# A change to a kernel

A Trainium2 kernel in Tile for eight cores. Each change is traced through the code before it is run; then its result is given, and at the end why.

## The inputs

From the reference program:

~~~python
D_MODEL = 1024
BATCH = 1
SEQ = 256
DEPTH = 1
N_HEADS_ATTN = 8
HEAD_DIM = 64
ATTN_WIDTH = N_HEADS_ATTN * HEAD_DIM
MOBA_BLOCK = 256
MOBA_TOPK = 3
Q_CHUNK = 32
ROPE_THETA = 500000.0
ROT_DIM = HEAD_DIM // 4
CONV_WIDTH = 512
CONV_K = 3
N_BRANCH = 2
IN_COLS = 3 * ATTN_WIDTH + 3 * CONV_WIDTH + N_BRANCH * D_MODEL
N_GROUPS = 4
EXPERTS_PER_GROUP = 8
N_EXPERTS = N_GROUPS * EXPERTS_PER_GROUP
TOPK_IN_GROUP = 2
D_EXPERT = 512
MOE_BLOCK = 128
N_MOD = 6
EPS = 1e-6
kernel_name = "hybrid_moba_shortconv_hmoe_block"
_drawn_inputs = setup_float32
def setup_float32(seed: int = 0) -> dict:
    key = jax.random.key(0)
    ks = jax.random.split(key, 24)
    L, D = DEPTH, D_MODEL
    f32 = jnp.float32
    nrm = lambda k, shape, s: jax.random.normal(k, shape, f32) * s
    return {
        "x": nrm(ks[0], (BATCH, SEQ, D), 1.0),
        "c": nrm(ks[1], (BATCH, D), 1.0),
        "w_ada": nrm(ks[2], (L, D, N_MOD * D), 0.5 * D ** -0.5),
        "b_ada": nrm(ks[3], (L, N_MOD * D), 0.02),
        "g_norm1": 1.0 + nrm(ks[4], (L, D), 0.02),
        "g_norm2": 1.0 + nrm(ks[5], (L, D), 0.02),
        "w_in": nrm(ks[6], (L, D, IN_COLS), D ** -0.5),
        "g_q": 1.0 + nrm(ks[7], (L, HEAD_DIM), 0.02),
        "g_k": 1.0 + nrm(ks[8], (L, HEAD_DIM), 0.02),
        "conv_w": nrm(ks[9], (L, CONV_K, CONV_WIDTH), CONV_K ** -0.5),
        "conv_b": nrm(ks[10], (L, CONV_WIDTH), 0.02),
        "w_pa": nrm(ks[11], (L, ATTN_WIDTH, D), ATTN_WIDTH ** -0.5),
        "w_pb": nrm(ks[12], (L, CONV_WIDTH, D), CONV_WIDTH ** -0.5),
        "w_o": nrm(ks[13], (L, D, D), D ** -0.5),
        "w_rg": nrm(ks[14], (L, D, N_GROUPS), D ** -0.5),
        "b_rg": nrm(ks[15], (L, N_GROUPS), 0.01),
        "w_re": nrm(ks[16], (L, D, N_EXPERTS), D ** -0.5),
        "b_re": nrm(ks[17], (L, N_EXPERTS), 0.01),
        "w1": nrm(ks[18], (L, N_EXPERTS, D, D_EXPERT), D ** -0.5),
        "w3": nrm(ks[19], (L, N_EXPERTS, D, D_EXPERT), D ** -0.5),
        "w2": nrm(ks[20], (L, N_EXPERTS, D_EXPERT, D), D_EXPERT ** -0.5),
    }
def setup_float32(seed=0):
    import zlib
    import numpy as np
    out = dict(_drawn_inputs(seed))
    spreads = {}
    factors = {'g_norm1': 5.427,
     'g_norm2': 27.151,
     'g_q': 64.0,
     'g_k': 64.0,
     'conv_b': 54.474,
     'b_rg': 200.0,
     'b_re': 64.0}
    for name, (base, spread) in spreads.items():
        noise = np.random.default_rng([zlib.crc32(name.encode()), seed]).standard_normal(out[name].shape)
        drawn = base * np.exp(spread * noise) if base else spread * noise
        out[name] = __import__('jax').numpy.asarray(drawn.astype(out[name].dtype))
    for name, factor in factors.items():
        out[name] = (out[name] * factor).astype(out[name].dtype)
    return out
def setup_inputs():
    return {k: jnp.asarray(v).astype(jnp.bfloat16) for k, v in setup_float32(0).items()}
~~~

## The kernel

This version passes the check below. Parts that the changes do not touch are left out, as marked.

~~~python
import numpy as np
import concourse.bass as bass
import concourse.tile as tile
from concourse import mybir
ALL = ("core_a", "core_b", "hbm")
BF = mybir.dt.bfloat16
F16 = mybir.dt.float16
F32 = mybir.dt.float32
I32 = mybir.dt.int32
AF = mybir.ActivationFunctionType
ALU = mybir.AluOpType
AX = mybir.AxisListType
EPS = 1e-6
CAP = 32
PIECES = ((0, 512), (512, 256), (768, 256))
WIN = 6
ET = mybir.EngineType
ENGINES = (ET.Pool, ET.Activation, ET.PE, ET.DVE, ET.SP)
GROUPS = [list(range(8))]
def input_shard_spec():
    return {
        "w_ada": (None, None, ALL),
# ... lines 23 to 33 left out
    }
def _const_tables():
    p = np.arange(128)
    pos = np.arange(256, dtype=np.float32)
    inv = (np.float32(500000.0) ** (-np.arange(0, 16, 2, dtype=np.float32) / np.float32(16))).astype(np.float32)
    ang = pos[:, None] * inv[None, :]
    cos, sin = np.cos(ang).astype(np.float32), np.sin(ang).astype(np.float32)
    both = np.concatenate([a.reshape(2, 128, 8).transpose(1, 0, 2).reshape(128, 16) for a in (cos, sin)], axis=1)
    return np.ascontiguousarray(both.astype(np.float32))
def kernel(tc, ins, outs):
# ... lines 44 to 49 left out
    with (tc.sbuf_pool(name="sb", bufs=1) as sb, tc.psum_pool(name="ps", bufs=4) as ps,
          tc.psum_pool(name="ph", bufs=4) as ph):
        def T(shape, dt, name):
            return sb.tile(shape, dt, name=name)
        early = tc.sbuf_pool(name="early", bufs=1)
        early_p = early.__enter__()
        def TE(shape, dt, name):
            return early_p.tile(shape, dt, name=name)
        def P(shape, dt, name):
            return ps.tile(shape, dt, name=name, tag="bank")
        def PH(shape, dt, name):
            return ph.tile(shape, dt, name=name, tag="hold")
        class Ordered:
            def __init__(self, engine):
                self.engine = engine
            def __getattr__(self, name):
                f = getattr(self.engine, name)
                def call(*args, **kwargs):
                    i = f(*args, **kwargs)
                    self.last = tc.keep_in_program_order(i)
                    return i
                return call
        sp = Ordered(nc.sync)
        dma = sp.dma_start
        vec = Ordered(nc.vector)
# ... lines 75 to 77 left out
        mm = pe.matmul
        tr = pe.transpose
        def after(i, j):
            tc.add_manual_dep(i.ins, j.ins.name,
                              mybir.DependencyInfo(mybir.DependencyClass.Sync, mybir.DependencyReason.DATA),
                              reason="order of loads")
        def mask(m, bits):
            vec.tensor_scalar(m.bitcast(I32), m.bitcast(I32), bits, None, op0=ALU.bitwise_and)
        act.preload_act_table_set("natural_log_exp_and_others")
# ... lines 87 to 91 left out
        win = TE([128, 8, 640], BF, "win")
        win_v = ins["w_in"][0].rearrange("(k p) c -> p k c", p=128)
        grow = T([1, 128], BF, "grow")
        crow = T([4, 64], BF, "crow")
        con = T([128, table.shape[1]], F32, "con")
        wro = T([128, 36], BF, "wro")
        wr = T([128, 8, 36], BF, "wr")
        def load_win64(j):
            return dma(out=win[:, :, 64 * j:64 * j + 64], in_=win_v[:, :, bass.ds(pid * 64 + 512 * j, 64)])
        def load_wada(i):
            return dma(out=wada[:, 2 * i:2 * i + 2, :], in_=wada_v[:, 2 * i:2 * i + 2, :])
        dma(out=xt[:, 0, :], in_=ins["x"][0, 0:128, :])
        dma(out=rows[0:8, :], in_=ins["c"][0].rearrange("(k p) -> k p", p=128))
        dma(out=xt[:, 1, :], in_=ins["x"][0, 128:256, :])
        dma(out=rows[8:14, :], in_=ins["b_ada"][0].rearrange("(k p) -> k p", p=128))
        load_wada(0)
        dma(out=rowsg[0:8, :], in_=ins["g_norm1"][0].rearrange("(k p) -> k p", p=128))
        load_wada(1)
        dma(out=rowsg[8:16, :], in_=ins["g_norm2"][0].rearrange("(k p) -> k p", p=128))
        load_wada(2)
        load_wada(3)
        dma(out=grow[:, 0:64], in_=ins["g_q"][0:1, :])
        dma(out=grow[:, 64:128], in_=ins["g_k"][0:1, :])
        for j in (1, 0, 2, 3):
            load_win64(j)
        dma(out=wro[:, 0:4], in_=ins["w_rg"][0])
        dma(out=wro[:, 4:36], in_=ins["w_re"][0])
        dma(out=crow[0:3, :], in_=ins["conv_w"][0])
        dma(out=crow[3:4, :], in_=ins["conv_b"][0:1, :])
        identf = T([128, 128], F32, "identf")
        identb = T([128, 128], BF, "identb")
# ... lines 123 to 131 left out
        pool.memset(trib[:], 0.0)
        pool.affine_select(out=trib[:], in_=trib[:], compare_op=ALU.is_ge, fill=-1e30, base=0,
                           pattern=[[-1, 128]], channel_multiplier=1)
        UO = T([128, 256], BF, "UO")
        pool.memset(UO[:], 1.0)
        pool.affine_select(out=UO[:, 0:128], in_=UO[:, 0:128], compare_op=ALU.is_ge, fill=0.0, base=0,
                           pattern=[[1, 128]], channel_multiplier=-1)
        onesb = T([128, 128], BF, "onesb")
        pool.memset(onesb[:], 1.0)
        onesf = T([128, 32], F32, "onesf")
        pool.memset(onesf[:], 1.0)
        epsc = T([128, 1], F32, "epsc")
        pool.memset(epsc[:], EPS)
        X = T([32, 32, 32], BF, "X")
        pool.tensor_copy(X[:], identf[0:32, 0:32].unsqueeze(2).to_broadcast([32, 32, 32]))
        u = T([128, 258], F32, "u")
        pool.memset(u[0:64, 0:2], 0.0)
        Wc = T([128, 8, 256], BF, "Wc")
        st = T([128, 6], F32, "st")
        pool.memset(st[:], 0.0)
        kc = T([128, 6], F32, "kc")
        for i, v in enumerate((1.04 * 512, 1.04 * 256, 1.04, 4.16, 1.0, 1.0)):
            pool.memset(kc[:, i:i + 1], v)
        SM = T([6, 8], F32, "SM")
        mod_s = T([128, 6], F32, "mod_s")
        mod = T([128, 8, 6], F32, "mod")
        yab = T([64, 8, 256], F16, "yab")
        YAB = T([128, 8, 256], F16, "YAB")
        YA = YAB[0:64]
        PP = T([128, 4, 8, 128], F16, "PP")
        part = [PP[:, i] for i in range(2)]
        PR = [PP[:, 2 + i] for i in range(2)]
        FR = [T([128, 8, 128], F32, "FR%d" % i) for i in range(2)]
# ... lines 165 to 167 left out
        H2 = T([128, 2, 1024], BF, "H2")
        CW = T([128, 2, 36], F32, "CW")
        X1S = T([128, 2, 128], BF, "X1S")
        NP = range(len(PIECES))
        ys = [T([128, w], BF, "ys%d" % n) for n, (_, w) in enumerate(PIECES)]
        YR = [T([128, 8, w // 8], BF, "YR%d" % n) for n, (_, w) in enumerate(PIECES)]
        os_ = [T([128, 2, w // 8], BF, "os%d" % n) for n, (_, w) in enumerate(PIECES)]
        OA = [T([128, 2, 8, w // 8], BF, "OA%d" % n) for n, (_, w) in enumerate(PIECES)]
        L = slice(0, 64)
        with tc.collective(replica_groups=GROUPS,
                           shared_outs=[t[:] for t in (mod, wr, H2, CW, X1S, *FR, *YR, *OA)] + [YA, SM[:], *PR],
                           sems=16) as cc:
            s_mod, s_w, s_s, s_a, s_p0, s_p1, s_h, s_c, s_x, s_y0, s_y1, s_y2, s_o0, s_o1, s_o2, s_f = cc.sems
            bc = cc.remote_dma_broadcast_einops
            colp = P([128, 14], BF, "colp")
            tr(colp[:], rows[:], identb[0:14, 0:14])
            cols = T([128, 30], F32, "cols")
            vec.tensor_copy(cols[:, 0:14], colp[:])
            th = T([128, 8], F32, "th")
            act.activation(th[:], cols[:, 0:8], AF.Exp, scale=-1.0)
            vec.tensor_scalar(th[:], th[:], 1.0, None, op0=ALU.add)
            vec.reciprocal(th[:], th[:])
# ... lines 190 to 200 left out
            modp = P([128, 6], F32, "modp")
            def modp_mm(k):
                for i in range(6):
                    m = mm(modp[:, i:i + 1], lhsT=wada[:, k, 128 * i:128 * i + 128], rhs=sc[:, k:k + 1],
                           start=(k == 0 and i == 0), stop=(k == 7), skip_group_check=True)
                return m
            def x_tr(t):
                for k in range(8):
                    tr(tp[k // 4][:, k % 4, 128 * t:128 * t + 128], xn[:, t, 128 * k:128 * k + 128], identh[:])
# ... lines 210 to 219 left out
            vec.tensor_add(mod_s[:], modp[:], cols[:, 8:14])
            i1 = bc(mod[:], mod_s[:], remote_sem=s_mod, repeat="R p f -> S p R f")
            iw = bc(wr[:], wro[:], remote_sem=s_w, repeat="R p f -> S p R f")
            after(dma(out=con[:], in_=con_d[:]), gate)
            for j in (5, 4):
                load_win64(j)
            wp = T([64, 8, 256], BF, "wp")
            with tc.If(branch < 4) as cmp:
                nc.sync.dma_start(out=wp[:], in_=ins["w_pa"][0].rearrange("(r p) c -> p r c", p=64))
            with cmp.Else():
                nc.sync.dma_start(out=wp[:], in_=ins["w_pb"][0].rearrange("(r p) c -> p r c", p=64))
            wo = T([128, 2, 8, 128], BF, "wo")
            dma(out=wo[:], in_=ins["w_o"][0].rearrange("(b p) (k c) -> p b k c", p=128, c=128))
            last = [dma(out=win[:, 4 * i:4 * i + 4, 384:640],
                        in_=win_v[:, 4 * i:4 * i + 4, bass.ds(pid * 256 + 3072, 256)]) for i in range(2)]
            brow = T([1, 36], BF, "brow")
            dma(out=brow[:, 0:4], in_=ins["b_rg"][0:1, :])
            dma(out=brow[:, 4:36], in_=ins["b_re"][0:1, :])
            def wload(out_, in_):
                i = dma(out=out_, in_=in_)
                if len(last) >= WIN:
                    after(i, last[-WIN])
                last.append(i)
# ... lines 243 to 264 left out
            xoT = T([128, 8, 32], F32, "xoT")
            act.copy(xoT[:], xoT_p[:])
            colg = P([128, 16], BF, "colg")
            tr(colg[:], rowsg[:], identb[0:16, 0:16])
            vec.tensor_copy(cols[:, 14:30], colg[:])
            grp = P([128, 128], F32, "grp")
            mm(grp[:], lhsT=onesb[0:1, :], rhs=grow[:], start=True, stop=True)
            grb = T([128, 2, 64], F32, "grb")
            act.copy(grb[:], grp[:].rearrange("p (a d) -> p a d", a=2))
            cc.wait_inc(s_mod, i1, acquire=[mod[:]])
            modf = mod[:].rearrange("p r f -> p (r f)")
            A1 = T([128, 8], F32, "A1")
            vec.scalar_tensor_tensor(A1[:], modf[:, 8:16], 1.0, cols[:, 14:22], op0=ALU.add, op1=ALU.mult)
            hT = TE([128, 8, 256], F16, "hT")
            KO = (0, 4, 1, 5, 2, 6, 3, 7)
            for k in KO:
                if k >= 4:
                    act.activation(hT[:, k, :], tp[k // 4][:, k % 4, :], AF.Identity, scale=A1[:, k:k + 1], bias=modf[:, k:k + 1])
                else:
                    vec.tensor_scalar(hT[:, k, :], tp[k // 4][:, k % 4, :], A1[:, k:k + 1], modf[:, k:k + 1],
                                      op0=ALU.mult, op1=ALU.add)
            vec.tensor_reduce(st[:, 4:5], modf[:, 16:24], axis=AX.X, op=ALU.max, apply_absolute_value=True)
            pool.tensor_mul(st[:, 4:5], st[:, 4:5], st[:, 4:5])
            A2 = T([128, 8], F32, "A2")
            vec.scalar_tensor_tensor(A2[:], modf[:, 32:40], 1.0, cols[:, 22:30], op0=ALU.add, op1=ALU.mult)
            qkvp = P([128, 2, 192], F32, "qkvp")
            for k in KO:
                for t in range(2):
                    mm(qkvp[:, t, :], lhsT=hT[:, k, 128 * t:128 * t + 128], rhs=win[:, k, 0:192],
                       start=(k == 0 and t == 0), stop=(k == 7), skip_group_check=True)
            cvx = PH([128, 2, 256], F32, "cvx")
            cvb = PH([128, 256], F32, "cvb")
            for k in range(8):
                for (a_, j) in ((0, 0), (1, 2)):
                    mm(cvx[L, a_, :], lhsT=win[:, k, 192 + 64 * j:256 + 64 * j], rhs=hT[:, k, :],
                       start=(k == 0 and a_ == 0), stop=(k == 7), skip_group_check=True)
            for k in range(8):
                mm(cvb[L], lhsT=win[:, k, 256:320], rhs=hT[:, k, :], start=(k == 0), stop=(k == 7))
            ccp = P([128, 4], BF, "ccp")
            tr(ccp[L, :], crow[:], identb[0:4, 0:4])
            gram = P([128, 2, 128], F32, "gram")
            for c2 in range(2):
                for r in range(8):
                    w = wp[:, r, 128 * c2:128 * c2 + 128]
                    mm(gram[:, 0, :], lhsT=w, rhs=w, start=(c2 == 0 and r == 0), stop=(c2 == 1 and r == 7), skip_group_check=True)
            for c2 in range(2):
                for k in range(8):
                    mm(gram[:, 1, :], lhsT=wo[:, c2, k, :], rhs=wo[:, c2, k, :], start=False, stop=(c2 == 1 and k == 7), skip_group_check=True)
            qk_ps = qkvp[:, :, 0:128].rearrange("p t (a d) -> p t a d", a=2)
            sq = T([128, 2, 2, 64], F32, "sq")
            act.activation(sq[:], qk_ps, AF.Square)
            qg = T([128, 2, 2, 64], F32, "qg")
            vec.tensor_mul(qg[:], qk_ps, grb[:].unsqueeze(1).to_broadcast([128, 2, 2, 64]))
            qss = T([128, 4], F32, "qss")
            vec.tensor_reduce(qss[:], sq[:].rearrange("p t a d -> p (t a) d"), axis=AX.X, op=ALU.add)
            scratch = Wc[:].rearrange("p a b -> p (a b)")[:, 0:256]
            sqs = T([64, 4], F32, "sqs")
            act.activation(scratch[:, 0:128].rearrange("p (t d) -> p t d", t=2), qkvp[:, :, 128:192], AF.Square, accum_out=st[:, 2:3])
            act.activation(scratch[L], cvx[L, 0, :], AF.Square, accum_out=sqs[:, 0:1])
            rq = T([128, 2, 2], F32, "rq")
            rqf = rq[:].rearrange("p t a -> p (t a)")
            act.activation(rqf, qss[:], AF.Ln, scale=1.0 / 64, bias=epsc[:])
            act.activation(rqf, rqf, AF.Exp, scale=-0.5)
            q16 = qg[:].rearrange("p t a d -> p (t a) d")[:, :, 0:16].rearrange("p f (h d) -> p f h d", h=2)
            ra = T([128, 4, 2, 8], F32, "ra")
            rb = T([128, 4, 2, 8], F32, "rb")
            c4v = c4.rearrange("p (f d) -> p f d", f=4).unsqueeze(2).to_broadcast([128, 4, 2, 8])
            s4v = s4.rearrange("p (f d) -> p f d", f=4).unsqueeze(2).to_broadcast([128, 4, 2, 8])
            vec.tensor_mul(ra[:], q16, c4v)
# ... lines 334 to 336 left out
            kr = T([128, 2, 64], F32, "kr")
            vec.tensor_mul(kr[:], qg[:, :, 1, :], rq[:, :, 1:2].to_broadcast([128, 2, 64]))
            rq8 = T([128, 2], F32, "rq8")
            vec.tensor_scalar(rq8[:], rq[:, :, 0], 0.125, None, op0=ALU.mult)
            act.activation(scratch[L], cvx[L, 1, :], AF.Square, accum_out=sqs[:, 1:2])
            act.activation(scratch[L], cvb[L], AF.Square, accum_out=sqs[:, 2:3])
            cc4 = T([128, 4], F32, "cc4")
            vec.tensor_copy(cc4[L], ccp[L])
            vec.tensor_reduce(st[:, 0:2], gram[:], axis=AX.X, op=ALU.max)
            c24 = T([64, 4], F32, "c24")
            pool.tensor_mul(c24[:], cc4[L], cc4[L])
            pool.tensor_add(c24[:, 0:1], c24[:, 0:1], c24[:, 1:2])
            pool.tensor_add(c24[:, 0:1], c24[:, 0:1], c24[:, 2:3])
            pool.tensor_mul(sqs[:, 3:4], sqs[:, 0:1], sqs[:, 1:2])
            pool.tensor_mul(sqs[:, 3:4], sqs[:, 3:4], c24[:, 0:1])
            pool.tensor_add(sqs[:, 3:4], sqs[:, 3:4], c24[:, 3:4])
            pool.tensor_mul(st[L, 3:4], sqs[:, 3:4], sqs[:, 2:3])
            xbs = T([128, 256], F32, "xbs")
            act.copy(xbs[L], cvx[L, 0, :])
            qT_p = P([64, 256], F32, "qT_p")
            kT_p = P([64, 256], F32, "kT_p")
            for t in range(2):
                tr(qT_p[:, 128 * t:128 * t + 128], qg[:, t, 0, :], identf[:])
            for t in range(2):
                tr(kT_p[:, 128 * t:128 * t + 128], kr[:, t, :], identf[:])
            qT = T([64, 256], F32, "qT")
            kT = T([64, 256], F32, "kT")
            act.copy(qT[:], qT_p[:])
            vec.tensor_copy(kT[:], kT_p[:])
            stp = P([6, 128], F32, "stp")
            tr(stp[:], st[:], identf[:])
            smx = T([6, 1], F32, "smx")
            vec.tensor_reduce(smx[:], stp[:], axis=AX.X, op=ALU.max)
            ism = bc(SM[:], smx[:], remote_sem=s_s, repeat="R p f -> S p (R f)")
            scp = P([128, 3, 128], F32, "scp")
            mm(scp[:, 0, :], lhsT=identb[:], rhs=trib[:], start=True, stop=False, skip_group_check=True)
            mm(scp[:, 2, :], lhsT=identb[:], rhs=trib[:], start=False, stop=False, skip_group_check=True)
            mm(scp[:, 0, :], lhsT=qT[:, 0:128], rhs=kT[:, 0:128], start=False, stop=True, skip_group_check=True)
            mm(scp[:, 1:3, :], lhsT=qT[:, 128:256], rhs=kT[:], start=False, stop=True, skip_group_check=True)
            y0 = T([128, 256], F32, "y0")
            vec.tensor_mul(u[L, 2:258], cvx[L, 1, :], xbs[L])
            gtp = PH([128, 2, 256], F32, "gtp")
            for j in (1, 0):
                for k in range(8):
                    mm(gtp[:, j, :], lhsT=win[:, k, 384 + 128 * j:512 + 128 * j], rhs=hT[:, k, :],
                       start=(k == 0 and j == 1), stop=(k == 7), skip_group_check=True)
            cc.wait_inc(s_s, ism, acquire=[SM[:]])
            gmx = T([6, 1], F32, "gmx")
            gm_ = P([128, 6], F32, "gm_")
            early.__exit__(None, None, None)
            late = tc.sbuf_pool(name="late", bufs=1, reuse_waits="tile")
            late_p = late.__enter__()
            W2 = late_p.tile([128, 4, 4, 1024], BF, name="W2")
# ... lines 390 to 404 left out
            pn = T([128, 3, 128], BF, "pn")
            act.activation(pex[:, 0, :], scp[:, 0, :], AF.Exp, scale=rq8[:, 0:1], bias=nmx[:, 0:1], accum_out=den[:, 0:1])
            act.activation(pex[:, 1:3, :], scp[:, 1:3, :], AF.Exp, scale=rq8[:, 1:2], bias=nmx[:, 1:2], accum_out=den[:, 1:2])
            vec.tensor_scalar(y0[L], u[L, 2:258], cc4[L, 2:3], cc4[L, 3:4], op0=ALU.mult, op1=ALU.add)
            vec.scalar_tensor_tensor(y0[L], u[L, 1:257], cc4[L, 1:2], y0[L], op0=ALU.mult, op1=ALU.add)
            vec.scalar_tensor_tensor(y0[L], u[L, 0:256], cc4[L, 0:1], y0[L], op0=ALU.mult, op1=ALU.add)
            vec.reciprocal(den[:], den[:])
            vec.tensor_scalar(pn[:, 0, :], pex[:, 0, :], den[:, 0:1], None, op0=ALU.mult)
            vec.tensor_scalar(pn[:, 1:3, :], pex[:, 1:3, :], den[:, 1:2], None, op0=ALU.mult)
            vec.tensor_reduce(gmx[:], SM[:], axis=AX.X, op=ALU.max)
            mm(gm_[:], lhsT=gmx[:].to_broadcast([6, 128]), rhs=identf[0:6, 0:6], start=True, stop=True)
            gmb = T([128, 6], F32, "gmb")
            sb2 = T([128, 3], F32, "sb2")
            rb2 = T([128, 3], F32, "rb2")
            rys = T([128, 1], F32, "rys")
            pT_p = P([128, 3, 128], BF, "pT_p")
            for b in range(3):
                tr(pT_p[:, b, :], pn[:, b, :], identb[:])
            pT = T([128, 3, 128], BF, "pT")
            vec.tensor_mul(gmb[:], gm_[:], kc[:])
            vec.tensor_add(sb2[:, 0:1], gmb[:, 2:3], gmb[:, 3:4])
            vec.tensor_mul(sb2[:, 1:2], sb2[:, 0:1], gmb[:, 0:1])
            vec.tensor_scalar(sb2[:, 2:3], sb2[:, 1:2], gmb[:, 1:2], gmb[:, 4:5], op0=ALU.mult, op1=ALU.mult)
            vec.tensor_scalar(sb2[:], sb2[:], 1e-30, None, op0=ALU.max)
            vec.tensor_scalar(sb2[:].bitcast(I32), sb2[:].bitcast(I32), 1, 0x7F800000, op0=ALU.logical_shift_right,
                              op1=ALU.bitwise_and)
            vec.reciprocal(rb2[:], sb2[:])
            vec.tensor_scalar(rys[:], rb2[:, 0:1], 2.0 ** -49, None, op0=ALU.mult)
            vec.tensor_copy(pT[:], pT_p[:])
            vec.scalar_tensor_tensor(yab[:, 4], y0[L], rys[L], cvb[L], op0=ALU.mult, op1=ALU.mult)
            act.copy(yab[:, 5], yab[:, 4])
            pool.tensor_copy(yab[:, 6:8], yab[:, 4:5].to_broadcast([64, 2, 256]))
            for i in range(2):
                yap = P([64, 256], F32, "yap")
                mm(yap[:, 0:128], lhsT=vsb[:, 0, :], rhs=pT[:, 0, :], start=True, stop=True)
                mm(yap[:, 128:256], lhsT=vsb[:, 0, :], rhs=pT[:, 1, :], start=True, stop=False)
                mm(yap[:, 128:256], lhsT=vsb[:, 1, :], rhs=pT[:, 2, :], start=False, stop=True)
                yap2 = yap[:].unsqueeze(1).to_broadcast([64, 2, 256])
                if i == 0:
                    act.activation(yab[:, 0:2], yap2, AF.Copy, scale=rys[L])
                else:
                    vec.tensor_scalar(yab[:, 2:4], yap2, rys[L], None, op0=ALU.mult)
            ia = bc(YA, yab[:], remote_sem=s_a, rearrange="R p S f -> S p R f")
            gt = T([128, 2, 256], F32, "gt")
            for j in (1, 0):
                act.activation(gt[:, j], gtp[:, j], AF.Exp, scale=-1.0)
                act.activation(gt[:, j], gt[:, j], AF.Ln, bias=onesf[:, 0:1])
                act.activation(gt[:, j], gt[:, j], AF.Exp, scale=-1.0)
            wrf = T([128, 8, 36], F32, "wrf")
            cc.wait_inc(s_w, iw, acquire=[wr[:]])
            vec.tensor_copy(wrf[:], wr[:])
            browf = T([1, 36], F32, "browf")
            vec.tensor_copy(browf[:], brow[:])
            shb = T([128, 8, 32], F32, "shb")
            vec.tensor_copy(shb[:], modf[:, 24:32].unsqueeze(2).to_broadcast([128, 8, 32]))
            lbp = P([32, 36], F32, "lbp")
            for k in range(8):
                mm(lbp[:], lhsT=shb[:, k, :], rhs=wrf[:, k, :], start=(k == 0), stop=False)
            mm(lbp[:], lhsT=onesf[0:1, :], rhs=browf[:], start=False, stop=True)
            lb = T([32, 36], F32, "lb")
            act.copy(lb[:], lbp[:])
            gs = T([128, 8], F32, "gs")
            rsm = T([128, 1], F32, "rsm")
            xsc = T([128, 1], F32, "xsc")
            vec.tensor_mul(rsm[:], rb2[:, 1:2], sb2[:, 0:1])
            vec.tensor_scalar(gs[:], modf[:, 16:24], sb2[:, 1:2], rb2[:, 2:3], op0=ALU.mult, op1=ALU.mult)
            vec.tensor_scalar(xsc[:], sb2[:, 2:3], 2.0 ** 49, None, op0=ALU.mult)
            cc.wait_inc(s_a, ia, acquire=[YA])
            pa = P([128, 2, 256], F32, "pa")
            m16 = T([128, 2, 256], F16, "m16")
            for c2 in range(2):
                for r in range(8):
                    mm(pa[:, c2, :], lhsT=wp[:, r, 128 * c2:128 * c2 + 128], rhs=YA[:, r, :], start=(r == 0), stop=(r == 7))
                vec.scalar_tensor_tensor(m16[:, c2], pa[:, c2], rsm[:], gt[:, c2], op0=ALU.mult, op1=ALU.mult)
            pps = [PH([128, 2, 256], F32, "pp%d" % g) for g in range(4)]
            for c2 in range(2):
                for k in range(8):
                    mm(pps[k // 2][:, k % 2, :], lhsT=wo[:, c2, k, :], rhs=m16[:, c2], start=(c2 == 0 and k % 2 == 0),
                       stop=(c2 == 1), skip_group_check=True)
            ip = []
            for k in range(8):
# ... lines 486 to 514 left out
            for g in range(2):
                cc.wait_inc((s_p0, s_p1)[g], ip[g], acquire=[PR[g]])
                K = slice(4 * g, 4 * g + 4)
                r4 = T([128, 4, 128], F32, "r4_%d" % g)
# ... lines 519 to 563 left out
            act.copy(x1v[:, :, 64:128].rearrange("p s (a d) -> p s a d", a=2),
                     x1p[:, 512:1024].rearrange("p (a s d) -> p s a d", a=2, s=8))
            cc.wait_inc(s_c, ic, acquire=[CW[:]])
            mask = T([128, 2, 32], BF, "mask")
            vec.tensor_tensor(mask[:], CW[:, :, 0:32], CW[:, :, 33:34].to_broadcast([128, 2, 32]), op=ALU.is_ge)
# ... lines 569 to 600 left out
            vec.tensor_mul(pmT[:], pTp[:], mT[:])
            cc.wait_inc(s_h, ih, acquire=[H2[:]])
            xg = T([128, 8, 128], BF, "xg")
            xgp = [PH([128, 4, 128], F32, "xgp%d" % g) for g in range(2)]
# ... lines 605 to 612 left out
            for i in loads:
                if i.ins.engine in before:
                    tc.add_manual_dep(i.ins, before[i.ins.engine].ins.name,
# ... lines 616 to 650 left out
            sl = late_p.tile([128, 512], F32, name="sl")
# ... lines 652 to 655 left out
            for f2 in range(2):
                F = slice(256 * f2, 256 * f2 + 256)
# ... lines 658 to 667 left out
            s_y, s_o = (s_y0, s_y1, s_y2), (s_o0, s_o1, s_o2)
            def down(n, behind=None):
                c0, w = PIECES[n]
                yp = PH([128, w], F32, "yp%d" % n)
                for f in range(4):
                    for e in range(4):
                        mm(yp[32 * e:32 * e + 32, :], lhsT=hidT[:, f, 32 * e:32 * e + 32],
                           rhs=W2[:, e, f, c0:c0 + w], start=(f == 0), stop=(f == 3))
                vec.tensor_mul(ys[n][:], yp[:], g2r[:, c0:c0 + w])
                if behind is not None:
                    after(pool.tensor_copy(ys[n][:, 0:1], ys[n][:, 0:1]), behind)
                iy[n] = bc(YR[n][:], ys[n][:].rearrange("p (s d) -> p s d", s=8), remote_sem=s_y[n],
                           rearrange="R p S f -> S p R f")
            def combine(n):
                c0, w = PIECES[n]
                cc.wait_inc(s_y[n], iy[n], acquire=[YR[n][:]])
                io = 0
                for h in range(2):
# ... lines 686 to 689 left out
                    io += bc(OA[n][:, h], os_[n][:, h], remote_sem=s_o[n], repeat="R p f -> S p R f")
                cc.wait_inc(s_o[n], io, acquire=[OA[n][:]])
                dma(out=out[0, :, c0:c0 + w].rearrange("(h p) d -> p h d", h=2),
                    in_=OA[n][:].rearrange("p h r d -> p h (r d)"))
            down(0, last[-5])
            for h in range(2):
                ix += bc(X1S[:, h, :], x1t[hq[h], :], remote_sem=s_x, rearrange="R p (S d) -> S (R p) d")
            cc.wait_inc(s_x, ix, acquire=[X1S[:]])
            with tc.If(over > CAP):
                ov = T([128, 2, 4], F32, "ov")
                vec.scalar_tensor_tensor(ov[:], posm[:, :, bass.ds(pid * 4, 4)], float(CAP), exo[:], op0=ALU.is_gt, op1=ALU.mult)
                Hn = H2
                HT = YAB[:].rearrange("p a b -> p (a b)")[:, 0:2048].bitcast(BF).rearrange("p (k t) -> p k t", k=8)
# ... lines 703 to 739 left out
                for h in range(2):
# ... lines 741 to 743 left out
                    fi += bc(FR[h][:], part[:, h], remote_sem=s_f, rearrange="R p S f -> S p R f")
                cc.wait_inc(s_f, fi, acquire=[FR[0][:], FR[1][:]])
                for h in range(2):
                    for r in range(1, 8):
# ... lines 748 to 756 left out
~~~

## The check

Each version is built for the chip and then run in the instruction-level simulator with its race detector on. The run must end, and the outputs must be finite and agree with the reference within bounds. A version can fail by a data race, a semaphore race, a deadlock, NaN or inf, wrong values, a read of memory that it has not written, or a refusal by the build. The simulator fills memory that was never written with NaN and refuses most reads of bytes that still belong to an earlier tile. Tile gives a tile its slot at its first write; tiles of one tag take their slots in the order in which the code first writes them, while other ready work may be reordered; a deadlock over slots is found when the kernel is built. The race detector takes semaphore waits and drains, with what follows from them, as order. Queue order serves between TensorE's matmuls and transposes, except in the row-tile case below; on another engine it does not order a compute instruction's write after an earlier compute instruction's read, whatever the distance. It also counts as data races, when nothing orders them, two engines on one PSUM bank and 32-partition quadrant, reads included; two matmuls from different row tiles of one tiling mode into one bank and quadrant; and two Pool instructions in which different Q7 cores both read or both write the same 16 partitions, the cores being counted from each operand's start partition. A wait on an engine's compute instruction covers its earlier compute instructions. Most reads of SBUF or PSUM bytes last written under another tensor's name are refused, padding included.

## Change 1, to the kernel above

~~~diff
--- before.py
+++ after.py
@@ -138,8 +138,9 @@
                            pattern=[[1, 128]], channel_multiplier=-1)
         onesb = T([128, 128], BF, "onesb")
         pool.memset(onesb[:], 1.0)
-        onesf = T([128, 32], F32, "onesf")
-        pool.memset(onesf[:], 1.0)
+        onesf128 = T([128, 128], F32, "onesf128")
+        pool.memset(onesf128[:], 1.0)
+        onesf = onesf128[:, 0:32]
         epsc = T([128, 1], F32, "epsc")
         pool.memset(epsc[:], EPS)
         X = T([32, 32, 32], BF, "X")
@@ -147,12 +148,12 @@
         u = T([128, 258], F32, "u")
         pool.memset(u[0:64, 0:2], 0.0)
         Wc = T([128, 8, 256], BF, "Wc")
-        st = T([128, 6], F32, "st")
-        pool.memset(st[:], 0.0)
-        kc = T([128, 6], F32, "kc")
-        for i, v in enumerate((1.04 * 512, 1.04 * 256, 1.04, 4.16, 1.0, 1.0)):
-            pool.memset(kc[:, i:i + 1], v)
-        SM = T([6, 8], F32, "SM")
+        st = T([128, 1], F32, "st")
+        gst = T([128, 2], F32, "gst")
+        tiny = T([128, 1], F32, "tiny")
+        pool.memset(tiny[:], 1e-30)
+        SM = T([1, 8], F32, "SM")
+        SG = T([2, 8], F32, "SG")
         mod_s = T([128, 6], F32, "mod_s")
         mod = T([128, 8, 6], F32, "mod")
         yab = T([64, 8, 256], F16, "yab")
@@ -175,9 +176,9 @@
         OA = [T([128, 2, 8, w // 8], BF, "OA%d" % n) for n, (_, w) in enumerate(PIECES)]
         L = slice(0, 64)
         with tc.collective(replica_groups=GROUPS,
-                           shared_outs=[t[:] for t in (mod, wr, H2, CW, X1S, *FR, *YR, *OA)] + [YA, SM[:], *PR],
-                           sems=16) as cc:
-            s_mod, s_w, s_s, s_a, s_p0, s_p1, s_h, s_c, s_x, s_y0, s_y1, s_y2, s_o0, s_o1, s_o2, s_f = cc.sems
+                           shared_outs=[t[:] for t in (mod, wr, H2, CW, X1S, *FR, *YR, *OA)] + [YA, SM[:], SG[:], *PR],
+                           sems=17) as cc:
+            s_mod, s_w, s_s, s_g, s_a, s_p0, s_p1, s_h, s_c, s_x, s_y0, s_y1, s_y2, s_o0, s_o1, s_o2, s_f = cc.sems
             bc = cc.remote_dma_broadcast_einops
             colp = P([128, 14], BF, "colp")
             tr(colp[:], rows[:], identb[0:14, 0:14])
@@ -225,9 +226,9 @@
                 load_win64(j)
             wp = T([64, 8, 256], BF, "wp")
             with tc.If(branch < 4) as cmp:
-                nc.sync.dma_start(out=wp[:], in_=ins["w_pa"][0].rearrange("(r p) c -> p r c", p=64))
+                dma(out=wp[:], in_=ins["w_pa"][0].rearrange("(r p) c -> p r c", p=64))
             with cmp.Else():
-                nc.sync.dma_start(out=wp[:], in_=ins["w_pb"][0].rearrange("(r p) c -> p r c", p=64))
+                dma(out=wp[:], in_=ins["w_pb"][0].rearrange("(r p) c -> p r c", p=64))
             wo = T([128, 2, 8, 128], BF, "wo")
             dma(out=wo[:], in_=ins["w_o"][0].rearrange("(b p) (k c) -> p b k c", p=128, c=128))
             last = [dma(out=win[:, 4 * i:4 * i + 4, 384:640],
@@ -271,6 +272,15 @@
             mm(grp[:], lhsT=onesb[0:1, :], rhs=grow[:], start=True, stop=True)
             grb = T([128, 2, 64], F32, "grb")
             act.copy(grb[:], grp[:].rearrange("p (a d) -> p a d", a=2))
+            ccp = P([128, 4], BF, "ccp")
+            tr(ccp[L, :], crow[:], identb[0:4, 0:4])
+            cc4 = T([128, 4], F32, "cc4")
+            vec.tensor_copy(cc4[L], ccp[L])
+            c24 = T([64, 4], F32, "c24")
+            pool.tensor_mul(c24[:], cc4[L], cc4[L])
+            pool.tensor_add(c24[:, 0:1], c24[:, 0:1], c24[:, 1:2])
+            pool.tensor_add(c24[:, 0:1], c24[:, 0:1], c24[:, 2:3])
+            pool.tensor_scalar(c24[:], c24[:], 4.16, None, op0=ALU.mult)
             cc.wait_inc(s_mod, i1, acquire=[mod[:]])
             modf = mod[:].rearrange("p r f -> p (r f)")
             A1 = T([128, 8], F32, "A1")
@@ -283,8 +293,6 @@
                 else:
                     vec.tensor_scalar(hT[:, k, :], tp[k // 4][:, k % 4, :], A1[:, k:k + 1], modf[:, k:k + 1],
                                       op0=ALU.mult, op1=ALU.add)
-            vec.tensor_reduce(st[:, 4:5], modf[:, 16:24], axis=AX.X, op=ALU.max, apply_absolute_value=True)
-            pool.tensor_mul(st[:, 4:5], st[:, 4:5], st[:, 4:5])
             A2 = T([128, 8], F32, "A2")
             vec.scalar_tensor_tensor(A2[:], modf[:, 32:40], 1.0, cols[:, 22:30], op0=ALU.add, op1=ALU.mult)
             qkvp = P([128, 2, 192], F32, "qkvp")
@@ -298,18 +306,6 @@
                 for (a_, j) in ((0, 0), (1, 2)):
                     mm(cvx[L, a_, :], lhsT=win[:, k, 192 + 64 * j:256 + 64 * j], rhs=hT[:, k, :],
                        start=(k == 0 and a_ == 0), stop=(k == 7), skip_group_check=True)
-            for k in range(8):
-                mm(cvb[L], lhsT=win[:, k, 256:320], rhs=hT[:, k, :], start=(k == 0), stop=(k == 7))
-            ccp = P([128, 4], BF, "ccp")
-            tr(ccp[L, :], crow[:], identb[0:4, 0:4])
-            gram = P([128, 2, 128], F32, "gram")
-            for c2 in range(2):
-                for r in range(8):
-                    w = wp[:, r, 128 * c2:128 * c2 + 128]
-                    mm(gram[:, 0, :], lhsT=w, rhs=w, start=(c2 == 0 and r == 0), stop=(c2 == 1 and r == 7), skip_group_check=True)
-            for c2 in range(2):
-                for k in range(8):
-                    mm(gram[:, 1, :], lhsT=wo[:, c2, k, :], rhs=wo[:, c2, k, :], start=False, stop=(c2 == 1 and k == 7), skip_group_check=True)
             qk_ps = qkvp[:, :, 0:128].rearrange("p t (a d) -> p t a d", a=2)
             sq = T([128, 2, 2, 64], F32, "sq")
             act.activation(sq[:], qk_ps, AF.Square)
@@ -319,8 +315,7 @@
             vec.tensor_reduce(qss[:], sq[:].rearrange("p t a d -> p (t a) d"), axis=AX.X, op=ALU.add)
             scratch = Wc[:].rearrange("p a b -> p (a b)")[:, 0:256]
             sqs = T([64, 4], F32, "sqs")
-            act.activation(scratch[:, 0:128].rearrange("p (t d) -> p t d", t=2), qkvp[:, :, 128:192], AF.Square, accum_out=st[:, 2:3])
-            act.activation(scratch[L], cvx[L, 0, :], AF.Square, accum_out=sqs[:, 0:1])
+            act.activation(scratch[:, 0:128].rearrange("p (t d) -> p t d", t=2), qkvp[:, :, 128:192], AF.Square, scale=1.02, accum_out=st[:])
             rq = T([128, 2, 2], F32, "rq")
             rqf = rq[:].rearrange("p t a -> p (t a)")
             act.activation(rqf, qss[:], AF.Ln, scale=1.0 / 64, bias=epsc[:])
@@ -338,19 +333,6 @@
             vec.tensor_mul(kr[:], qg[:, :, 1, :], rq[:, :, 1:2].to_broadcast([128, 2, 64]))
             rq8 = T([128, 2], F32, "rq8")
             vec.tensor_scalar(rq8[:], rq[:, :, 0], 0.125, None, op0=ALU.mult)
-            act.activation(scratch[L], cvx[L, 1, :], AF.Square, accum_out=sqs[:, 1:2])
-            act.activation(scratch[L], cvb[L], AF.Square, accum_out=sqs[:, 2:3])
-            cc4 = T([128, 4], F32, "cc4")
-            vec.tensor_copy(cc4[L], ccp[L])
-            vec.tensor_reduce(st[:, 0:2], gram[:], axis=AX.X, op=ALU.max)
-            c24 = T([64, 4], F32, "c24")
-            pool.tensor_mul(c24[:], cc4[L], cc4[L])
-            pool.tensor_add(c24[:, 0:1], c24[:, 0:1], c24[:, 1:2])
-            pool.tensor_add(c24[:, 0:1], c24[:, 0:1], c24[:, 2:3])
-            pool.tensor_mul(sqs[:, 3:4], sqs[:, 0:1], sqs[:, 1:2])
-            pool.tensor_mul(sqs[:, 3:4], sqs[:, 3:4], c24[:, 0:1])
-            pool.tensor_add(sqs[:, 3:4], sqs[:, 3:4], c24[:, 3:4])
-            pool.tensor_mul(st[L, 3:4], sqs[:, 3:4], sqs[:, 2:3])
             xbs = T([128, 256], F32, "xbs")
             act.copy(xbs[L], cvx[L, 0, :])
             qT_p = P([64, 256], F32, "qT_p")
@@ -362,12 +344,17 @@
             qT = T([64, 256], F32, "qT")
             kT = T([64, 256], F32, "kT")
             act.copy(qT[:], qT_p[:])
+            for i in range(2):
+                act.activation(scratch[L], cvx[L, i, :], AF.Square, accum_out=sqs[:, i:i + 1])
+            act.activation(scratch[L], cvb[L], AF.Square, accum_out=sqs[:, 2:3])
+            pool.tensor_mul(sqs[:, 3:4], sqs[:, 0:1], sqs[:, 1:2])
+            pool.tensor_mul(sqs[:, 3:4], sqs[:, 3:4], c24[:, 0:1])
+            pool.tensor_add(sqs[:, 3:4], sqs[:, 3:4], c24[:, 3:4])
+            pool.tensor_mul(sqs[:, 3:4], sqs[:, 3:4], sqs[:, 2:3])
+            pool.tensor_add(st[L], st[L], sqs[:, 3:4])
             vec.tensor_copy(kT[:], kT_p[:])
-            stp = P([6, 128], F32, "stp")
-            tr(stp[:], st[:], identf[:])
-            smx = T([6, 1], F32, "smx")
-            vec.tensor_reduce(smx[:], stp[:], axis=AX.X, op=ALU.max)
-            ism = bc(SM[:], smx[:], remote_sem=s_s, repeat="R p f -> S p (R f)")
+            for k in range(8):
+                mm(cvb[L], lhsT=win[:, k, 256:320], rhs=hT[:, k, :], start=(k == 0), stop=(k == 7))
             scp = P([128, 3, 128], F32, "scp")
             mm(scp[:, 0, :], lhsT=identb[:], rhs=trib[:], start=True, stop=False, skip_group_check=True)
             mm(scp[:, 2, :], lhsT=identb[:], rhs=trib[:], start=False, stop=False, skip_group_check=True)
@@ -375,14 +362,23 @@
             mm(scp[:, 1:3, :], lhsT=qT[:, 128:256], rhs=kT[:], start=False, stop=True, skip_group_check=True)
             y0 = T([128, 256], F32, "y0")
             vec.tensor_mul(u[L, 2:258], cvx[L, 1, :], xbs[L])
-            gtp = PH([128, 2, 256], F32, "gtp")
-            for j in (1, 0):
+            stp = P([1, 128], F32, "stp")
+            tr(stp[:], st[:], identf[:])
+            gtp_ = PH([128, 2, 256], F32, "gtp")
+            gtp = [gtp_[:, j] for j in range(2)]
+            def gate_mm(j):
                 for k in range(8):
-                    mm(gtp[:, j, :], lhsT=win[:, k, 384 + 128 * j:512 + 128 * j], rhs=hT[:, k, :],
-                       start=(k == 0 and j == 1), stop=(k == 7), skip_group_check=True)
-            cc.wait_inc(s_s, ism, acquire=[SM[:]])
-            gmx = T([6, 1], F32, "gmx")
-            gm_ = P([128, 6], F32, "gm_")
+                    mm(gtp[j], lhsT=win[:, k, 384 + 128 * j:512 + 128 * j], rhs=hT[:, k, :], start=(k == 0), stop=(k == 7))
+            gate_mm(0)
+            gate_mm(1)
+            gram = P([128, 2, 128], F32, "gram")
+            for c2 in range(2):
+                for r in range(8):
+                    w = wp[:, r, 128 * c2:128 * c2 + 128]
+                    mm(gram[:, 0, :], lhsT=w, rhs=w, start=(c2 == 0 and r == 0), stop=(c2 == 1 and r == 7), skip_group_check=True)
+            for c2 in range(2):
+                for k in range(8):
+                    mm(gram[:, 1, :], lhsT=wo[:, c2, k, :], rhs=wo[:, c2, k, :], start=False, stop=(c2 == 1 and k == 7), skip_group_check=True)
             early.__exit__(None, None, None)
             late = tc.sbuf_pool(name="late", bufs=1, reuse_waits="tile")
             late_p = late.__enter__()
@@ -406,48 +402,50 @@
             act.activation(pex[:, 0, :], scp[:, 0, :], AF.Exp, scale=rq8[:, 0:1], bias=nmx[:, 0:1], accum_out=den[:, 0:1])
             act.activation(pex[:, 1:3, :], scp[:, 1:3, :], AF.Exp, scale=rq8[:, 1:2], bias=nmx[:, 1:2], accum_out=den[:, 1:2])
             vec.tensor_scalar(y0[L], u[L, 2:258], cc4[L, 2:3], cc4[L, 3:4], op0=ALU.mult, op1=ALU.add)
+            smx = T([1, 1], F32, "smx")
+            vec.tensor_reduce(smx[:], stp[:], axis=AX.X, op=ALU.max)
+            ism = bc(SM[:], smx[:], remote_sem=s_s, repeat="R p f -> S p (R f)")
             vec.scalar_tensor_tensor(y0[L], u[L, 1:257], cc4[L, 1:2], y0[L], op0=ALU.mult, op1=ALU.add)
             vec.scalar_tensor_tensor(y0[L], u[L, 0:256], cc4[L, 0:1], y0[L], op0=ALU.mult, op1=ALU.add)
             vec.reciprocal(den[:], den[:])
             vec.tensor_scalar(pn[:, 0, :], pex[:, 0, :], den[:, 0:1], None, op0=ALU.mult)
             vec.tensor_scalar(pn[:, 1:3, :], pex[:, 1:3, :], den[:, 1:2], None, op0=ALU.mult)
-            vec.tensor_reduce(gmx[:], SM[:], axis=AX.X, op=ALU.max)
-            mm(gm_[:], lhsT=gmx[:].to_broadcast([6, 128]), rhs=identf[0:6, 0:6], start=True, stop=True)
-            gmb = T([128, 6], F32, "gmb")
-            sb2 = T([128, 3], F32, "sb2")
-            rb2 = T([128, 3], F32, "rb2")
-            rys = T([128, 1], F32, "rys")
+            vec.tensor_reduce(gst[:], gram[:], axis=AX.X, op=ALU.max)
             pT_p = P([128, 3, 128], BF, "pT_p")
             for b in range(3):
                 tr(pT_p[:, b, :], pn[:, b, :], identb[:])
             pT = T([128, 3, 128], BF, "pT")
-            vec.tensor_mul(gmb[:], gm_[:], kc[:])
-            vec.tensor_add(sb2[:, 0:1], gmb[:, 2:3], gmb[:, 3:4])
-            vec.tensor_mul(sb2[:, 1:2], sb2[:, 0:1], gmb[:, 0:1])
-            vec.tensor_scalar(sb2[:, 2:3], sb2[:, 1:2], gmb[:, 1:2], gmb[:, 4:5], op0=ALU.mult, op1=ALU.mult)
-            vec.tensor_scalar(sb2[:], sb2[:], 1e-30, None, op0=ALU.max)
-            vec.tensor_scalar(sb2[:].bitcast(I32), sb2[:].bitcast(I32), 1, 0x7F800000, op0=ALU.logical_shift_right,
-                              op1=ALU.bitwise_and)
-            vec.reciprocal(rb2[:], sb2[:])
-            vec.tensor_scalar(rys[:], rb2[:, 0:1], 2.0 ** -49, None, op0=ALU.mult)
             vec.tensor_copy(pT[:], pT_p[:])
-            vec.scalar_tensor_tensor(yab[:, 4], y0[L], rys[L], cvb[L], op0=ALU.mult, op1=ALU.mult)
-            act.copy(yab[:, 5], yab[:, 4])
-            pool.tensor_copy(yab[:, 6:8], yab[:, 4:5].to_broadcast([64, 2, 256]))
+            stg = P([2, 128], F32, "stg")
+            tr(stg[:], gst[:], identf[:])
+            smg = T([2, 1], F32, "smg")
+            vec.tensor_reduce(smg[:], stg[:], axis=AX.X, op=ALU.max)
+            isg = bc(SG[:], smg[:], remote_sem=s_g, repeat="R p f -> S p (R f)")
+            cc.wait_inc(s_s, ism, acquire=[SM[:]])
+            yb = T([64, 256], F32, "yb")
+            vec.tensor_mul(yb[:], y0[L], cvb[L])
+            gmx = T([1, 1], F32, "gmx")
+            vec.tensor_reduce(gmx[:], SM[:], axis=AX.X, op=ALU.max)
+            yaps = []
             for i in range(2):
                 yap = P([64, 256], F32, "yap")
                 mm(yap[:, 0:128], lhsT=vsb[:, 0, :], rhs=pT[:, 0, :], start=True, stop=True)
                 mm(yap[:, 128:256], lhsT=vsb[:, 0, :], rhs=pT[:, 1, :], start=True, stop=False)
                 mm(yap[:, 128:256], lhsT=vsb[:, 1, :], rhs=pT[:, 2, :], start=False, stop=True)
-                yap2 = yap[:].unsqueeze(1).to_broadcast([64, 2, 256])
-                if i == 0:
-                    act.activation(yab[:, 0:2], yap2, AF.Copy, scale=rys[L])
-                else:
-                    vec.tensor_scalar(yab[:, 2:4], yap2, rys[L], None, op0=ALU.mult)
+                yaps.append(yap[:].unsqueeze(1).to_broadcast([64, 2, 256]))
+            gm_ = P([128, 1], F32, "gm_")
+            mm(gm_[:], lhsT=onesf128[0:1, :], rhs=gmx[:], start=True, stop=True)
+            rys = T([128, 1], F32, "rys")
+            act.activation(rys[:], gm_[:], AF.Ln, scale=2.0 ** -30, bias=tiny[:])
+            act.activation(rys[:], rys[:], AF.Exp, scale=-0.5)
+            act.activation(yab[:, 0:2], yaps[0], AF.Copy, scale=rys[L])
+            vec.tensor_scalar(yab[:, 4], yb[:], rys[L], None, op0=ALU.mult)
+            vec.tensor_scalar(yab[:, 2:4], yaps[1], rys[L], None, op0=ALU.mult)
+            pool.tensor_scalar(yab[:, 5:8], yb[:].unsqueeze(1).to_broadcast([64, 3, 256]), rys[L], None, op0=ALU.mult)
             ia = bc(YA, yab[:], remote_sem=s_a, rearrange="R p S f -> S p R f")
             gt = T([128, 2, 256], F32, "gt")
             for j in (1, 0):
-                act.activation(gt[:, j], gtp[:, j], AF.Exp, scale=-1.0)
+                act.activation(gt[:, j], gtp[j], AF.Exp, scale=-1.0)
                 act.activation(gt[:, j], gt[:, j], AF.Ln, bias=onesf[:, 0:1])
                 act.activation(gt[:, j], gt[:, j], AF.Exp, scale=-1.0)
             wrf = T([128, 8, 36], F32, "wrf")
@@ -463,19 +461,38 @@
             mm(lbp[:], lhsT=onesf[0:1, :], rhs=browf[:], start=False, stop=True)
             lb = T([32, 36], F32, "lb")
             act.copy(lb[:], lbp[:])
+            gmod = T([128, 1], F32, "gmod")
+            vec.tensor_reduce(gmod[:], modf[:, 16:24], axis=AX.X, op=ALU.max, apply_absolute_value=True)
+            gmT = P([1, 128], F32, "gmT")
+            tr(gmT[:], gmod[:], identf[:])
+            gmx2 = T([1, 2], F32, "gmx2")
+            vec.tensor_reduce(gmx2[:, 0:1], gmT[:], axis=AX.X, op=ALU.max)
+            gmb = P([128, 4], F32, "gmb")
+            mm(gmb[:, 2:3], lhsT=onesf128[0:1, :], rhs=gmx2[:, 0:1], start=True, stop=True)
+            cc.wait_inc(s_g, isg, acquire=[SG[:]])
+            gmg = T([2, 1], F32, "gmg")
+            vec.tensor_reduce(gmg[:], SG[:], axis=AX.X, op=ALU.max)
+            mm(gmb[:, 0:2], lhsT=gmg[:].to_broadcast([2, 128]), rhs=identf[0:2, 0:2], start=True, stop=True)
+            r3 = T([128, 3], F32, "r3")
+            act.activation(r3[:, 0:1], gmb[:, 0:1], AF.Ln, scale=1.04 * 512, bias=tiny[:])
+            act.activation(r3[:, 1:2], gmb[:, 1:2], AF.Ln, scale=1.04 * 256, bias=tiny[:])
+            act.activation(r3[:, 0:2], r3[:, 0:2], AF.Exp, scale=-0.5)
+            vec.tensor_scalar(r3[:, 2:3], gmb[:, 2:3], 1e-30, None, op0=ALU.max)
+            vec.reciprocal(r3[:, 2:3], r3[:, 2:3])
+            rsm = r3[:, 0:1]
             gs = T([128, 8], F32, "gs")
-            rsm = T([128, 1], F32, "rsm")
+            vec.tensor_scalar(gs[:], modf[:, 16:24], r3[:, 1:2], r3[:, 2:3], op0=ALU.mult, op1=ALU.mult)
             xsc = T([128, 1], F32, "xsc")
-            vec.tensor_mul(rsm[:], rb2[:, 1:2], sb2[:, 0:1])
-            vec.tensor_scalar(gs[:], modf[:, 16:24], sb2[:, 1:2], rb2[:, 2:3], op0=ALU.mult, op1=ALU.mult)
-            vec.tensor_scalar(xsc[:], sb2[:, 2:3], 2.0 ** 49, None, op0=ALU.mult)
+            vec.tensor_mul(xsc[:], rys[:], r3[:, 0:1])
+            vec.tensor_scalar(xsc[:], xsc[:], r3[:, 1:2], r3[:, 2:3], op0=ALU.mult, op1=ALU.mult)
+            vec.reciprocal(xsc[:], xsc[:])
             cc.wait_inc(s_a, ia, acquire=[YA])
             pa = P([128, 2, 256], F32, "pa")
             m16 = T([128, 2, 256], F16, "m16")
             for c2 in range(2):
                 for r in range(8):
                     mm(pa[:, c2, :], lhsT=wp[:, r, 128 * c2:128 * c2 + 128], rhs=YA[:, r, :], start=(r == 0), stop=(r == 7))
-                vec.scalar_tensor_tensor(m16[:, c2], pa[:, c2], rsm[:], gt[:, c2], op0=ALU.mult, op1=ALU.mult)
+                vec.scalar_tensor_tensor(m16[:, c2], pa[:, c2], rsm, gt[:, c2], op0=ALU.mult, op1=ALU.mult)
             pps = [PH([128, 2, 256], F32, "pp%d" % g) for g in range(4)]
             for c2 in range(2):
                 for k in range(8):
~~~

### Trace

1. Hunks in order.
- `onesf128` [128,128] F32 replaces `onesf`, which becomes a view of 32 columns.
- `st` shrinks to [128,1] without its memset; `gst`, `tiny` and `SG` are new, `kc` goes, and `SM` is [1,8].
- `sems=17`, with `s_g` and `SG` added to the shared outputs.
- The `wp` loads inside the If go through `dma`.
- `ccp`, `cc4` and `c24` move ahead of the wait on `s_mod`.
- The `st[:, 4:5]` lines go.
- The eight `cvb` matmuls, `ccp` and `gram` leave their early place.
- The Square of v uses scale 1.02 into `st[:]`; the Square of `cvx[L, 0, :]` leaves.
- The statistics block leaves, and returns after `act.copy(qT[:], qT_p[:])`, followed by `tensor_copy(kT)` and the `cvb` matmuls.
- `stp` becomes [1,128]; the gate matmuls become `gate_mm`; `gram` follows them.
- `ism`, `stg`, `isg`, `yb`, `yaps`, `gm_` and `rys` are rearranged.
- `gmb`, `r3`, `gs` and `xsc` are rebuilt before the wait on `s_a`.

2. `onesf128`. The memset writes all 128 columns, and `onesf` is a view under the same tensor name. `onesf[:, 0:1]` and `onesf[0:1, :]` keep their shapes, and `lhsT=onesf128[0:1, :]` is [1,128]. All bytes are written before use. Closed.

3. `st` without a memset. Does any partition stay unwritten? `accum_out=st[:]` on input `qkvp[:, :, 128:192]` covers all 128 partitions. `pool.tensor_add(st[L], st[L], sqs[:, 3:4])` then touches 64, and `tr(stp[:], st[:], identf[:])` comes after both in the code, so the tile dependencies order it. `sqs` columns 0, 1 and 2 are accumulator outputs, and column 3 is written by the first `tensor_mul`. The add is closed as far as `st` itself goes; the source of `sqs[:, 2:3]` is taken up in step 6.

4. The new semaphore. `isg = bc(SG[:], smg[:], remote_sem=s_g, ...)` is matched by `cc.wait_inc(s_g, isg, acquire=[SG[:]])`, and `s_s` still has one sender line and one wait. The unpacking has 17 names: mod, w, s, g, a, p0, p1, h, c, x, y0, y1, y2, o0, o1, o2, f. That equals `sems=17`. Each is used by its own broadcast, so no wait on `s_g` or `s_s` is met by the other's increments.

5. The `wp` loads. `dma` is `sp.dma_start`, which issues the same SP load and adds `keep_in_program_order`. What that helper does across the edge of an If is not in the code, and the Trainium skill does not say. This is left open as a small risk.

6. `cvb`. The tile is created by `cvb = PH([128, 256], F32, "cvb")`, and the first loop after it now writes only `cvx[L, a_, :]`. Who writes `cvb` before its first read? The lines in the new code order are:
- `act.copy(qT[:], qT_p[:])`
- `act.activation(scratch[L], cvx[L, i, :], AF.Square, accum_out=sqs[:, i:i + 1])` for i = 0, 1
- `act.activation(scratch[L], cvb[L], AF.Square, accum_out=sqs[:, 2:3])`
- five Pool operations
- `vec.tensor_copy(kT[:], kT_p[:])`
- `for k in range(8): mm(cvb[L], lhsT=win[:, k, 256:320], ...)`

The Square reads 64 partitions by 256 columns of `cvb`, and the first write of that tile, k = 0 with `start=True`, stands later in the code. The middle trip k = 4 and the last trip k = 7 also come later.

7. Could reordering put the matmuls ahead of the Square? Dependencies are tracked from the order in which the code makes the accesses: the Square is traced first, so the later matmuls are writes after that read, and the edge runs from the Square to the matmul. No edge makes the Square wait for the sum. Could a left-out line write `cvb`? The span from the creation of `cvb` to the Square has one omission, the three lines after `vec.tensor_mul(ra[:], q16, c4v)`, in the middle of the rotary computation. `cvb` is the convolution's projection, and its full sum over k is visibly in the later loop; a second writer there would have to be an overwritten duplicate. Nothing printed supports one.

8. What the read meets. A tile gets its slot at its first write, so at the Square `cvb` has no written bytes and no slot of its own. Its pool `ph` has 4 slots under tag "hold"; whatever bank is behind it holds either unwritten memory or an earlier tile's data. In the first case the fill is NaN, in the second the read is refused. Either way it is a read of something not written under that name. A build that stops for want of a slot would be the other form of the same fault.

9. Consequence if it ran: `sqs[:, 2:3]` feeds `pool.tensor_mul(sqs[:, 3:4], sqs[:, 3:4], sqs[:, 2:3])`, then `st`, `smx`, `gmx` and `rys`. A wrong value could reach the scale of every `yab` block. That comes after the read itself.

10. `gate_mm`. j = 0 runs k = 0..7 with start at k = 0, then j = 1 starts in the same bank (2 × 256 F32 is 2 KiB). The PSUM page of the Trainium skill says a starting matmul clears the written bits of the whole bank and not the data. Half 0 is complete by then, so it keeps its sum and half 1 overwrites. Closed.

11. `gmb` columns. `gmb[:, 2:3]` is written by a complete single matmul, and `gmb[:, 0:2]` follows with its own start; column 2's data survives. Column 3 is never written, but the reads are 0, 1 and 2 only. Closed.

12. Scales. `rys` is (S·2^-30 + 1e-30)^-1/2, about 2^15/sqrt(S), so an attention value bounded by sqrt(S) stays near 32768 in F16, below 65504. `xsc` is the reciprocal of `rys`·r3[0]·r3[1]·r3[2], which undoes the same factors applied through `rys`, `rsm` and `gs`. Algebraically consistent.

13. Pool legality. `pool.tensor_scalar(yab[:, 5:8], yb..., rys[L], ...)` reads `yb` and `rys` and writes `yab`, all SBUF at partition 0. `c24` reads `cc4`, which VectorE copied from PSUM. No Pool operand is in PSUM, and each core stays on its own partitions. Closed.

14. "bank" slots. `yap` twice and `gm_` hold three of four slots while `rys` waits on `gm_`. `gm_` needs `gmx` from the `s_s` wait, and not a free fourth slot. `stg` is released by its reduce before that. No cycle appears in the printed order.

15. Weighing. The certain fault is the Square of `cvb` ahead of its eight matmuls; it is independent of schedule because the traced order puts the write after the read. The `dma` inside the If is a small unknown. The forecast is a failure by reading `cvb` before anything has written it, with a build-time refusal or slot deadlock as less likely forms of the same fault.

Verdict before the run: it reads memory that it has not written, or goes out of bounds (chance of passing: 3 in 100).

### Result

The version read memory that it had not written, or went out of bounds.

~~~text
concourse.bass_interp.WorkerFailure: Worker process crashed during simulation: 1 (exit code 1), 2 (exit code 1), 3 (exit code 1), 4 (exit code 1), 5 (exit code 1), 6 (exit code 1), 7 (exit code 1), 8 (exit code 1)
Worker 1 raised RuntimeError: Attempt to read data for psum tensor cvb_458 (id: 11) accessed memory that's uninitialized
(The other workers' errors are in this exception's `raised`, and on stderr.)
~~~

## Trying a fix

Step 6 found this fault. The tensor `cvb_458` that every worker names is `cvb`, read by the Square into `sqs[:, 2:3]` before its eight matmuls. The repair must trace those matmuls first; lifting their loop above the Squares keeps the TensorE order of change 1.

~~~diff
--- before.py
+++ after.py
@@ -345,4 +345,6 @@
             kT = T([64, 256], F32, "kT")
             act.copy(qT[:], qT_p[:])
+            for k in range(8):
+                mm(cvb[L], lhsT=win[:, k, 256:320], rhs=hT[:, k, :], start=(k == 0), stop=(k == 7))
             for i in range(2):
                 act.activation(scratch[L], cvx[L, i, :], AF.Square, accum_out=sqs[:, i:i + 1])
@@ -354,6 +356,4 @@
             pool.tensor_add(st[L], st[L], sqs[:, 3:4])
             vec.tensor_copy(kT[:], kT_p[:])
-            for k in range(8):
-                mm(cvb[L], lhsT=win[:, k, 256:320], rhs=hT[:, k, :], start=(k == 0), stop=(k == 7))
             scp = P([128, 3, 128], F32, "scp")
             mm(scp[:, 0, :], lhsT=identb[:], rhs=trib[:], start=True, stop=False, skip_group_check=True)
~~~

The Square of `cvb` is now traced after the k = 7 matmul, so it waits for the complete sum. The matmuls still stand between the transposes and `scp`, and `cvb` still follows `cvx` and precedes `gtp` in the hold slots. No tile or semaphore is added. The failing version was built, so the loads in the If passed the build. The remaining risk is a later fault in the new scales or broadcasts that the first one hid. Chance of passing: 80 in 100.

The patched version passed the check.

The run confirms that the printed patch passes; it was not run on a chip. The patch cures the fault and keeps the TensorE order of change 1, giving up only the code place of the `cvb` loop after the `kT` copy. The Square of `cvb` and its Pool operations could instead have moved below the matmuls. "that every worker names" says too much: the printed message is from "Worker 1", and the others' texts are not shown.

## Why change 1 failed

Tile takes dependencies from the order in which the code makes the accesses, so a read traced ahead of the write it needs gets no edge from it. Before the change the eight `cvb` matmuls stood straight after the `cvx` loop, ahead of every Square in the statistics.

The result on a chip could be harmed: by the PSUM page of the Trainium skill, PSUM keeps what earlier kernels left, so the Square would sum stale values into the accumulator, hence into `st` and the scale `rys`. `xsc` is built from `rys` to undo it, so the harm would come through the range and precision of the F16 values in between; its size was not measured.

The trace in hindsight. The forecast before the run was right. Steps 6 and 7 decided it and hold: step 6 by the order of the accesses, step 7 by the direction of the dependency. Step 7 also leaned on three left-out lines; the message confirms that none of them wrote `cvb` first. Step 5's doubt about `dma` inside the If is answered as far as the build and the simulator go: the patched version keeps those lines and passes.

To carry over. When a change moves the writes or the reads of a tile, list its accesses in the new code order and check that each read comes after all the writes whose values it needs; that the first access is a write is not enough if the sum is still incomplete.
